# A change to a kernel

A Trainium2 kernel in raw Bass. Each change is traced through the code before it is run; then its result is given, and at the end why.

## The inputs

From the reference program:

~~~python
D_MODEL = 1024
BATCH = 1
SEQ = 256
DEPTH = 2
CONV_WIDTH = 512
CONV_HEADS = 8
CONV_HEAD_DIM = CONV_WIDTH // CONV_HEADS
CONV_K = 3
GMLP_WIDTH = 512
GMLP_HEADS = 4
GMLP_HEAD_DIM = GMLP_WIDTH // GMLP_HEADS
CHUNK = 128
MIX_WIDTH = CONV_WIDTH + GMLP_WIDTH
IN_PROJ_WIDTH = 3 * CONV_WIDTH + 2 * GMLP_WIDTH
D_FF_DENSE = 2816
N_EXPERTS = 8
TOP_K = 2
D_FF_EXPERT = 3584
N_DENSE = (DEPTH + 1) // 2
N_MOE = DEPTH // 2
ALPHA = (2 * DEPTH) ** 0.25
BETA = (8 * DEPTH) ** -0.25
LN_EPS = 1e-5
RMS_EPS = 1e-6
kernel_name = "hybrid_conv_sgu_moe_deepnorm"
_drawn_inputs = setup_inputs
def setup_inputs(seed: int = 0) -> dict:
    key = jax.random.key(seed)
    ks = jax.random.split(key, 24)
    n = jax.random.normal
    f32 = jnp.float32
    return {
        "x": n(ks[0], (BATCH, SEQ, D_MODEL), f32),
        "w_in": n(ks[1], (DEPTH, D_MODEL, IN_PROJ_WIDTH), f32) * D_MODEL ** -0.5,
        "conv_w": n(ks[2], (DEPTH, CONV_K, CONV_WIDTH), f32) * CONV_K ** -0.5,
        "v_g": 1.0 + 0.01 * n(ks[3], (DEPTH, GMLP_WIDTH), f32),
        "v_b": 0.01 * n(ks[4], (DEPTH, GMLP_WIDTH), f32),
        "w_s": n(ks[5], (DEPTH, GMLP_HEADS, CHUNK, CHUNK), f32) * CHUNK ** -0.5,
        "b_s": 1.0 + 0.01 * n(ks[6], (DEPTH, GMLP_HEADS, CHUNK), f32),
        "out_g": 1.0 + 0.01 * n(ks[7], (DEPTH, MIX_WIDTH), f32),
        "w_out": n(ks[8], (DEPTH, MIX_WIDTH, D_MODEL), f32) * (BETA * MIX_WIDTH ** -0.5),
        "ln1_g": 1.0 + 0.01 * n(ks[9], (DEPTH, D_MODEL), f32),
        "ln1_b": 0.01 * n(ks[10], (DEPTH, D_MODEL), f32),
        "ln2_g": 1.0 + 0.01 * n(ks[11], (DEPTH, D_MODEL), f32),
        "ln2_b": 0.01 * n(ks[12], (DEPTH, D_MODEL), f32),
        "w_gate": n(ks[13], (N_DENSE, D_MODEL, D_FF_DENSE), f32) * D_MODEL ** -0.5,
        "w_up": n(ks[14], (N_DENSE, D_MODEL, D_FF_DENSE), f32) * D_MODEL ** -0.5,
        "w_down": n(ks[15], (N_DENSE, D_FF_DENSE, D_MODEL), f32) * (BETA * D_FF_DENSE ** -0.5),
        "w_router": n(ks[16], (N_MOE, D_MODEL, N_EXPERTS), f32) * D_MODEL ** -0.5,
        "we_gate": n(ks[17], (N_MOE, N_EXPERTS, D_MODEL, D_FF_EXPERT), f32) * D_MODEL ** -0.5,
        "we_up": n(ks[18], (N_MOE, N_EXPERTS, D_MODEL, D_FF_EXPERT), f32) * D_MODEL ** -0.5,
        "we_down": n(ks[19], (N_MOE, N_EXPERTS, D_FF_EXPERT, D_MODEL), f32) * (BETA * D_FF_EXPERT ** -0.5),
    }
def setup_inputs(seed=0):
    import zlib
    import numpy as np
    out = dict(_drawn_inputs(seed))
    spreads = {}
    factors = {'v_g': 8.0,
     'v_b': 8.0,
     'b_s': 8.0,
     'out_g': 8.0,
     'ln1_g': 3.076,
     'ln1_b': 2.963,
     'ln2_g': 3.458,
     'ln2_b': 3.134}
    for name, (base, spread) in spreads.items():
        noise = np.random.default_rng([zlib.crc32(name.encode()), seed]).standard_normal(out[name].shape)
        drawn = base * np.exp(spread * noise) if base else spread * noise
        out[name] = __import__('jax').numpy.asarray(drawn.astype(out[name].dtype))
    for name, factor in factors.items():
        out[name] = (out[name] * factor).astype(out[name].dtype)
    return out
~~~

## The kernel

This version passes the check below. Parts that the changes do not touch are left out, as marked.

~~~python
import concourse.bass as bass
from concourse import mybir
from contextlib import ExitStack
P = 128
BANK = 512
DEPTH = 2
ALPHA = (2 * DEPTH) ** 0.25
LN_EPS = 1e-5
RMS_EPS = 1e-6
TINY = 2.0 ** -126
TOP_K = 2
def hybrid_trunk_kernel(nc, x_in, w_in, conv_w, v_g, v_b, w_s, b_s, out_g, w_out, ln1_g, ln1_b, ln2_g, ln2_b,
# ... lines 13 to 20 left out
    _, TOK, D = x_in.shape
    NT = TOK // P
    KD = D // P
    CW = conv_w.shape[2]
    TAPS = conv_w.shape[1]
    CB = CW // P
# ... lines 27 to 34 left out
    PARTS = 4
    HALF = 2 * P
    COL = 512
    MIX = 2 * 5 + 4
    GROUPS = FF_D // HALF
# ... lines 40 to 43 left out
    DENSE_AT = MIX
    MIX1_AT = DENSE_AT + 3 * GROUPS
# ... lines 46 to 59 left out
    with ctx:
        def sb(name, shape, dt=f32):
            return ctx.enter_context(nc.sbuf_tensor(name, shape, dt))
        def sem(name):
            return ctx.enter_context(nc.semaphore(name))
        raw = sb("raw", [P, RING, PIECE])
        w_hi = sb("w_hi", [P, PARTS, PIECE], f32r)
        w_lo = sb("w_lo", [P, PARTS, PIECE], f32r)
        x = sb("x", [P, NT, D])
        t_both = sb("t_both", [P, 2 * KD * TOK], f32r)
        a_hi = sb("a_hi", [P, KD * TOK], f32r)
        a_lo = sb("a_lo", [P, KD * TOK], f32r)
        pick = sb("pick", [P, NT, 2, P], f32r)
        ln_rows = sb("ln_rows", [P, 2, D])
# ... lines 74 to 80 stand in the diff
        chan_rows = sb("chan_rows", [N_CHAN, P])
        chan = sb("chan", [P, 64])
        wr = sb("wr", [P, KD, E])
        slot_iota = sb("slot_iota", [P, TOK])
        margin = sb("margin", [P, E, E])
        mask = sb("mask", [P, NT, E], f32r)
        small = sb("small", [P, 208])
# ... lines 88 to 91 left out
        with ExitStack() as mixers:
            def early(name, shape):
                return mixers.enter_context(nc.sbuf_tensor(name, shape, f32))
# ... lines 95 to 104 left out
        more_rows = sb("more_rows", [P, D])
        slot_rows = nc.dram_tensor("slot_rows", [(E - 1) * P, D], f32, kind="Internal").ap()
        token_rows = nc.dram_tensor("token_rows", [TOK, D], f32, kind="Internal").ap()
        v = work[:, 0:1024].rearrange("p (n c) -> p n c", n=NT)
        gmlp_sq = work[:, 0:1024].rearrange("p (c t) -> p c t", c=CB)
        cg = work[:, 1024:2048].rearrange("p (c t) -> p c t", c=CB)
# ... lines 111 to 117 stand in the diff
        ws_raw = y_work[:, 0:1024].rearrange("p (l s) -> p l s", s=P)
        silu_buf = y_work[:, 0:1024].rearrange("p (i c t) -> p i c t", i=2, c=2)
        h_buf = y_work[:, 1024:2048].rearrange("p (i c t) -> p i c t", i=2, c=2)
        silu_e = y_work[:, 0:1024].rearrange("p (i f) -> p i f", i=2)
# ... lines 122 to 128 left out
        squared = work[:, 3088:4112]
        before_whole, ones_whole = work[:, 3088:3216], work[:, 3216:3344]
        ids_whole = work[:, 3344:3344 + 2 * NT].rearrange("p (n i) -> p n i", n=NT)
        centred = y_work[:, :].rearrange("p (n d) -> p n d", n=NT)
# ... lines 133 to 143 left out
        stats = small[:, 0:12]
        mv = [small[:, 12:14], small[:, 14:16]]
        var_eps = small[:, 16:20]
# ... lines 147 to 149 left out
        eps_ln = small[:, 26:27]
        row_sums = small[:, 182:186]
        neg_mean = small[:, 186:188]
        squares = small[:, 188:190]
# ... lines 154 to 179 left out
        accp = ctx.enter_context(nc.psum_tensor("accp", [P, 4, BANK], f32))
        turn = ctx.enter_context(nc.psum_tensor("turn", [P, 4, BANK], f32))
# ... lines 182 to 187 left out
        slot_filled = [sem(f"slot_filled{i}") for i in range(RING)]
        rows_copied, h_turned = sem("rows_copied"), sem("h_turned")
        vrows_reloaded, ln_reloaded = sem("vrows_reloaded"), sem("ln_reloaded")
        hi_done, split_done, piece_used = sem("hi_done"), sem("split_done"), sem("piece_used")
        x_loaded = [[sem(f"x_loaded{n}{half}") for half in range(2)] for n in range(NT)]
        first_filled = [sem(f"first_filled{c}") for c in range(len(FIRST))]
        first_hi, first_split, v0_done = sem("first_hi"), sem("first_split"), sem("v0_done")
        ws_loaded, chan_loaded, vrows_loaded, bs_loaded, ln_loaded, wr_loaded = (
            sem(n) for n in ("ws_loaded", "chan_loaded", "vrows_loaded", "bs_loaded", "ln_loaded",
                             "wr_loaded"))
        ident_zero, ident_ready, consts_ready, before_ones, ws_masked, mean_conv_ready = (
            sem(n) for n in ("ident_zero", "ident_ready", "consts_ready", "before_ones", "ws_masked",
                             "mean_conv_ready"))
        x_transposed, ws_transposed, chan_transposed = sem("x_transposed"), sem("ws_transposed"), sem("chan_transposed")
        wsT_ready, chan_ready, xT_hi_ready, xT_ready = (
            sem(n) for n in ("wsT_ready", "chan_ready", "xT_hi_ready", "xT_ready"))
# ... lines 204 to 211 stand in the diff
            sem(n) for n in ("conv_mean", "gmlp_mean", "rms_log", "rms_ready", "y_normed", "y_hi_ready", "y_ready"))
        sum_done, ln_var, ln_rstd, ln_norm = (sem(n) for n in ("sum_done", "ln_var", "ln_rstd", "ln_norm"))
        centred_ready, rows_copied_dve = sem("centred_ready"), sem("rows_copied_dve")
        router_consts, consts_rounded, bias_summed, bias_spread, bias_ready, pos_kept = (
            sem(n) for n in ("router_consts", "consts_rounded", "bias_summed", "bias_spread", "bias_ready", "pos_kept"))
        silu_ready, h_whole, h_hi_ready, h_ready = (sem(n) for n in ("silu_ready", "h_whole", "h_hi_ready", "h_ready"))
        logits_done, gap_ready, gap_exp, mask_ready, pos_done, counts_ready, pick_ready, x_hi_ready, x_lo_ready = (
            sem(n) for n in ("logits_done", "gap_ready", "gap_exp", "mask_ready", "pos_done", "counts_ready",
                             "pick_ready", "x_hi_ready", "x_lo_ready"))
        gathered, xg_hi_ready, xg_lo_ready, xg_turned, xg_rounded, xg_done = (
            sem(n) for n in ("gathered", "xg_hi_ready", "xg_lo_ready", "xg_turned", "xg_rounded", "xg_done"))
        tokens_written, tokens_summed, tokens_known, tokens_loaded = (
            sem(n) for n in ("tokens_written", "tokens_summed", "tokens_known", "tokens_loaded"))
        slots_written, slots_read = sem("slots_written"), sem("slots_read")
        e_silu, e_h, e_hT, e_hT_hi, e_hT_lo, ys_kept, ys_written, scattered, acc_added = (
            sem(n) for n in ("e_silu", "e_h", "e_hT", "e_hT_hi", "e_hT_lo", "ys_kept", "ys_written", "scattered",
                             "acc_added"))
        rows_chosen, rows_loaded = sem("rows_chosen"), [sem(f"rows_loaded{k}") for k in range(TOP_K)]
        over_loaded, over_hi, over_split, over_used, over_pick, over_gathered, over_xg = (
            sem(n) for n in ("over_loaded", "over_hi", "over_split", "over_used", "over_pick", "over_gathered",
                             "over_xg"))
        over_silu, over_h, over_hT, over_hT_hi, over_hT_lo, over_ys_hi, over_ys, over_scattered, over_added = (
            sem(n) for n in ("over_silu", "over_h", "over_hT", "over_hT_hi", "over_hT_lo", "over_ys_hi", "over_ys",
                             "over_scattered", "over_added"))
        half_summed, last_ys_hi, last_ys = sem("half_summed"), sem("last_ys_hi"), sem("last_ys")
        row_mean, row_squares, out_scaled, out_ready = (
            sem(n) for n in ("row_mean", "row_squares", "out_scaled", "out_ready"))
        over_sums = sem("over_sums")
        out_written, dve_step = sem("out_written"), sem("dve_step")
# ... lines 241 to 247 left out
        def transposed(build, n, half=1):
            return 2 * (NT * build + n) + half + 1
# ... lines 250 to 268 left out
        def _(sp):
# ... lines 270 to 290 left out
            def small_inputs(i):
# ... lines 292 to 298 left out
                if i == 4:
                    for j, a in enumerate((ln1_g, ln1_b)):
                        sp.dma_start(ln_rows[:, j, :], a[0].partition_broadcast(P)).then_inc(ln_loaded, 16)
# ... lines 302 to 348 left out
        def _(pool):
            nc.gpsimd.memset(ident[:], 0.0).then_inc(ident_zero, 1)
            pool.wait_ge(ident_zero, 1)
            nc.gpsimd.affine_select(out=ident[:], in_=ident[:], compare_op=ALU.not_equal, fill=1.0, base=0,
                                    pattern=[[-1, P]], channel_multiplier=1).then_inc(ident_ready, 1)
# ... lines 354 to 360 stand in the diff
                nc.gpsimd.memset(ones_whole, 1.0)
                nc.gpsimd.iota(slot_iota[:], pattern=[[1, TOK]], base=0, channel_multiplier=0,
                               allow_small_or_imprecise_dtypes=True)
# ... lines 364 to 377 left out
            def layer_norm(number, following):
                for n in range(NT):
                    power(ln_var, ln_rstd, 2 + n, NT * number + n + 1)
                pool.wait_ge(ln_norm, transposed(number, 1, 1))
                for i, a in enumerate(following):
                    pool.dma_start(ln_rows[:, i, :], a.partition_broadcast(P)).then_inc(ln_reloaded, 16)
# ... lines 384 to 424 left out
        def _(act):
# ... lines 426 to 432 left out
            def split_hi(p):
                act.wait_ge(slot_filled[p % RING], 16 * fills(p))
                if p >= PARTS:
                    act.wait_ge(piece_used, upto(p - PARTS))
                nc.scalar.copy(w_hi[:, p % PARTS, :], raw[:, p % RING, :]).then_inc(hi_done, 1)
            def splits(first, last):
                for p in range(first, last + 1):
                    split_hi(p)
            def used(p):
                act.wait_ge(piece_used, upto(p))
            def round_xT(build, n, half, source):
                nc.scalar.copy(xT_hi[:, 4 * half:4 * half + 4, n * P:(n + 1) * P], source).then_inc(xT_hi_ready, 1)
            def round_tile(build, n):
                for half in range(2):
                    act.wait_ge(x_transposed, transposed(build, n, half))
                    round_xT(build, n, half, turn[:, 2 * n + half, :].rearrange("p (k t) -> p k t", t=P))
            def first_parts(p):
                for c, (piece, k0, k1) in enumerate(FIRST):
                    if piece == p:
# ... lines 452 to 457 stand in the diff
                first_parts(n)
            splits(2, 3)
            for l in range(DEPTH):
                at = l * MIX1_AT
# ... lines 462 to 468 left out
                for i in range(2):
# ... lines 470 to 472 left out
                    split_hi(at + 6 + i)
                splits(at + 8, at + 10)
                for i in range(2):
                    act.wait_ge(y_conv_raw, 2 * l + i + 1)
                    nc.scalar.activation(conv_sq[:, 2 * i:2 * i + 2, :], y[:, 2 * i:2 * i + 2, :],
# ... lines 478 to 484 stand in the diff
                def roots(group, mean_sem, means, buf):
                    for i in range(2):
                        act.wait_ge(mean_sem, 2 * l + i + 1)
                        nc.scalar.activation(buf[:, 2 * i:2 * i + 2, :], means[:, 2 * i:2 * i + 2, :],
                                             ACT.Ln, bias=eps_rms).then_inc(rms_log, 1)
                    for i in range(2):
                        act.wait_ge(rms_log, 4 * l + 2 * group + i + 1)
                        nc.scalar.activation(buf[:, 2 * i:2 * i + 2, :], buf[:, 2 * i:2 * i + 2, :], ACT.Exp,
                                             scale=-0.5).then_inc(rms_ready, 1)
                def round_y(group, i):
                    act.wait_ge(y_normed, 4 * l + 2 * group + i + 1)
                    c = CB * group + 2 * i
                    nc.scalar.copy(y_hi[:, c:c + 2, :], y[:, c:c + 2, :]).then_inc(y_hi_ready, 1)
                if l == 0:
                    act.wait_ge(consts_ready, 1)
# ... lines 500 to 503 left out
                for i in range(2):
                    used(at + 8 + i)
                    nc.scalar.activation(y[:, CB + 2 * i:CB + 2 * i + 2, :], turn_half[:, 2 * i:2 * i + 2, :],
                                         ACT.Gelu).then_inc(u_gelu, 1)
                    if i == 0:
                        split_hi(at + 12)
# ... lines 510 to 524 stand in the diff
                    for j in range(GROUPS):
                        p = DENSE_AT + 3 * j + 3
                        if j == 0:
                            used(dense_up(0))
                            nc.scalar.activation(silu_buf[:, 0], accp[:, 0:2, 0:HALF], ACT.Silu).then_inc(silu_ready, 1)
                            split_hi(p + 1)
                            act.wait_ge(h_turned, 1)
                            nc.scalar.copy(h_hi[:, 0], accp[:, 2, :].rearrange("p (b t) -> p b t", b=2)).then_inc(
# ... lines 533 to 536 left out
                        nc.scalar.copy(gate_rest, turn[:, 0:2, HALF:BANK]).then_inc(gate_copied, 1)
# ... lines 538 to 540 left out
                        if j < GROUPS - 1:
                            used(dense_up(j))
                            nc.scalar.copy(up_rest, turn[:, 2:4, HALF:BANK]).then_inc(up_copied, 1)
                            split_hi(p + 1)
# ... lines 545 to 564 stand in the diff
                                   turn[:, 2 * n + half, :].rearrange("p (k t) -> p k t", t=P)).then_inc(rows_copied, 1)
                if n:
                    split_hi(MOE_AT + 2)
                act.wait_ge(ln_norm, transposed(2, n, 1))
                nc.scalar.copy(x_hi[:, n, :], x[:, n, :]).then_inc(x_hi_ready, 1)
            split_hi(MOE_AT + 3)
            nc.scalar.preload_act_table(ACT.Exp)
            for b in range(4):
                act.wait_ge(gathered, b + 1)
                nc.scalar.copy(first_hi_tokens[:, 2 * b:2 * b + 2], pairs_hi[:, 2 * b:2 * b + 2]).then_inc(xg_hi_ready, 1)
# ... lines 575 to 577 left out
            def silu_step(i):
                used(step_at(i) + 1)
                nc.scalar.activation(silu_e[:, i % 2, :], turn[:, 2 * (i % 2), :], ACT.Silu).then_inc(e_silu, 1)
            def round_h(i):
                act.wait_ge(e_hT, i + 1)
                nc.scalar.copy(hT_hi[:], accp[:, 2, :]).then_inc(e_hT_hi, 1)
            def round_last_h():
                act.wait_ge(e_hT, N_STEPS)
                for half in range(2):
# ... lines 587 to 590 left out
                    nc.scalar.copy(hT_hi[:, cols], accp[:, 2, cols]).then_inc(e_hT_hi, 1)
            def keep_ys(e):
# ... lines 593 to 595 left out
                nc.scalar.copy(ys_rows[:], y_sum).then_inc(ys_kept, 1)
            def copy_pick():
                act.wait_ge(slots_written, 1)
                nc.scalar.copy(pickT[:, 1, :], accp[:, 3, TOK:2 * TOK]).then_inc(slots_read, 1)
            def round_tokens(e, half):
                act.wait_ge(xg_turned, half_of(e, half) + 1)
                nc.scalar.copy(xg_hi[e % 2][:, 4 * half:4 * half + 4, :], misc_tokens).then_inc(xg_rounded, 1)
# ... lines 603 to 640 left out
            def overflow(e):
# ... lines 642 to 656 left out
                for s in range(STEPS):
# ... lines 658 to 663 left out
                    nc.scalar.activation(silu_e[:, 0, :], turn[:, 0, :], ACT.Silu).then_inc(over_silu, 1)
                    act.wait_ge(over_hT, e * STEPS + (s + 1))
                    nc.scalar.copy(hT_hi[:], accp[:, 2, :]).then_inc(over_hT_hi, 1)
# ... lines 667 to 670 left out
                nc.scalar.copy(ys_hi[:], y_sum).then_inc(over_ys_hi, 1)
# ... lines 672 to 683 left out
        def _(dve):
            steps = [0]
            def step(ins):
                steps[0] += 1
                ins.then_inc(dve_step, 1)
                dve.wait_ge(dve_step, steps[0])
            def rest_of(out, whole, hi):
                return nc.vector.tensor_tensor(out, whole, hi.bitcast(f32), ALU.subtract)
            def split_lo(p):
                dve.wait_ge(hi_done, p - 1)
                rest_of(w_lo[:, p % PARTS, :], raw[:, p % RING, :], w_hi[:, p % PARTS, :]).then_inc(split_done, 1)
            def splits(first, last):
                for p in range(first, last + 1):
                    split_lo(p)
            def used(p):
                dve.wait_ge(piece_used, upto(p))
# ... lines 700 to 704 left out
            def rest_of_tile(build, n):
                for half in range(2):
                    rest_of_xT(build, n, half, turn[:, 2 * n + half, :].rearrange("p (k t) -> p k t", t=P))
            def statistics(rows_ap, n, at, width, eps, var_sem):
                for i in range(width // 512):
                    last = nc.vector.bn_stats(stats[:, 6 * i:6 * i + 6], rows_ap[:, i * 512:(i + 1) * 512])
                step(last)
                variance(n, at, width // 512, eps, var_sem)
# ... lines 713 to 781 stand in the diff
            def choose(e):
                for n in range(NT):
                    last = nc.vector.tensor_scalar(pick[:, n, e % 2, :], slot_iota[:, 0:P], slot_of[:, n, e:e + 1],
                                                   None, ALU.is_equal)
                last.then_inc(pick_ready, 1)
            step(nc.vector.memset(mean_conv[:].bitcast(f32), 0.0))
# ... lines 788 to 791 left out
            def first_part(c):
                p, k0, k1 = FIRST[c]
                dve.wait_ge(first_hi, c + 1)
                part = slice(k0 * HALF, k1 * HALF)
                rest_of(w_lo[:, p, part], raw[:, p, part], w_hi[:, p, part]).then_inc(first_split, 1)
# ... lines 797 to 805 left out
            for l in range(DEPTH):
# ... lines 807 to 809 left out
                for n in range(NT):
# ... lines 811 to 817 left out
                    nc.vector.tensor_tensor(v[:, n, :], v[:, n, :], v_rows[:, 1, :], ALU.add).then_inc(v_ready, 1)
# ... lines 819 to 824 left out
                for i in range(2):
# ... lines 826 to 828 left out
                    nc.vector.tensor_tensor(q[:, 2 * i:2 * i + 2, 2:], turn_half[:, 2 * i:2 * i + 2, :],
                                            cg[:, 2 * i:2 * i + 2, :], ALU.mult).then_inc(q_ready, 1)
# ... lines 831 to 837 left out
                for k in range(1, TAPS):
# ... lines 839 to 842 left out
                    step(last)
                split_lo(at + 9)
                for i in range(2):
                    used(at + 6 + i)
                    nc.vector.tensor_tensor(y[:, 2 * i:2 * i + 2, :], turn_half[:, 4 + 2 * i:6 + 2 * i, :],
                                            conv[:, 2 * i:2 * i + 2, :], ALU.mult).then_inc(y_conv_raw, 1)
# ... lines 849 to 856 stand in the diff
                    for i in range(2):
                        dve.wait_ge(rms_ready, 4 * l + 2 * group + i + 1)
                        for c in (2 * i, 2 * i + 1):
                            last = nc.vector.scalar_tensor_tensor(out=y[:, c0 + c, :], in0=y[:, c0 + c, :],
                                                                  scalar=out_g_col(l, c0 + c), in1=buf[:, c, :],
                                                                  op0=ALU.mult, op1=ALU.mult)
                        last.then_inc(y_normed, 1)
                def rest_of_y(group, i):
                    dve.wait_ge(y_hi_ready, 4 * l + 2 * group + i + 1)
                    c = CB * group + 2 * i
                    rest_of(y_lo[:, c:c + 2, :], y[:, c:c + 2, :], y_hi[:, c:c + 2, :]).then_inc(y_ready, 1)
# ... lines 868 to 878 left out
                rest_of_y(0, 1)
                dve.wait_ge(zb_ready, l + 1)
                for i in range(2):
# ... lines 882 to 893 stand in the diff
                    layer_norm(0, at + 13)
                    splits(DENSE_AT + 2, DENSE_AT + 3)
                    dve.wait_ge(router_consts, 1)
# ... lines 897 to 903 left out
                    nc.vector.tensor_reduce(bias_part, bias_terms.rearrange("p k e -> p e k"), X,
                                            ALU.add).then_inc(bias_summed, 1)
                    for j in range(GROUPS):
                        p = DENSE_AT + 3 * j + 3
                        if j:
                            dve.wait_ge(gate_copied, j)
                            nc.vector.tensor_tensor(silu_buf[:, j % 2], turn[:, 0:2, 0:HALF], gate_rest,
                                                    ALU.add).then_inc(gate_summed, 1)
                            split_lo(p)
                        if j == 0:
                            dve.wait_ge(silu_ready, 1)
                            used(dense_up(0))
                            nc.vector.tensor_tensor(h_buf[:, 0], accp[:, 0:2, HALF:BANK], silu_buf[:, 0],
                                                    ALU.mult).then_inc(h_whole, 1)
                        elif j < GROUPS - 1:
                            dve.wait_ge(up_copied, j)
                            nc.vector.tensor_tensor(h_buf[:, j % 2], turn[:, 2:4, 0:HALF], up_rest,
                                                    ALU.add).then_inc(up_summed, 1)
                            dve.wait_ge(silu_ready, j + 1)
                            dve.wait_ge(up_summed, j)
                            nc.vector.tensor_tensor(h_buf[:, j % 2], h_buf[:, j % 2], silu_buf[:, j % 2],
                                                    ALU.mult).then_inc(h_whole, 1)
                        else:
                            dve.wait_ge(silu_ready, j + 1)
                            used(dense_up(j))
                            nc.vector.tensor_tensor(h_buf[:, j % 2], turn_half[:, 4:6, :], silu_buf[:, j % 2],
                                                    ALU.mult).then_inc(h_whole, 1)
# ... lines 931 to 937 left out
                        rest_of(h_lo[:, j % 2], whole, h_hi[:, j % 2]).then_inc(h_ready, 1)
                        if j < GROUPS - 1:
                            split_lo(p + 2)
# ... lines 941 to 953 stand in the diff
            finish_tile(1)
            def low_rows(n, cols):
                dve.wait_ge(x_hi_ready, n + 1)
                rest_of(x_lo[:, n, cols], x[:, n, cols], x_hi[:, n, cols]).then_inc(x_lo_ready, 1)
# ... lines 958 to 983 left out
            nc.vector.scalar_tensor_tensor(out=slot_of[:, :, 0:E], in0=pos, scalar=1000.0, in1=chosen, op0=ALU.add,
                                           op1=ALU.mult).then_inc(pos_kept, 1)
# ... lines 986 to 999 left out
            nc.vector.tensor_reduce(gap, tmp_e, X, ALU.add).then_inc(gap_ready, 1)
# ... lines 1001 to 1076 left out
            def finish_experts(means):
                dve.wait_ge(acc_added, added(ALL_ROWS))
                def rest_of_sums(c):
                    cols = LAST[c]
                    dve.wait_ge(last_ys_hi, c + 1)
                    rest_of(ys_lo[:, cols], last_sum(cols), ys_hi[:, cols]).then_inc(last_ys, 1)
                def add_last(c, n, sums):
                    cols = LAST[c]
                    dve.wait_ge(scattered, NT * c + n + 1)
                    nc.vector.scalar_tensor_tensor(out=x[:, n, cols], in0=last_bank(n, cols),
                                                   scalar=combine[:, n, E - 1:E], in1=x[:, n, cols], op0=ALU.mult,
                                                   op1=ALU.add, accum_out=sums).then_inc(acc_added, 1)
# ... lines 1089 to 1098 left out
                for n in range(NT):
                    add_last(2, n, row_sums[:, 2 * n + 1:2 * n + 2])
                    if means:
                        dve.wait_ge(acc_added, added(ALL_ROWS + 2 * NT + n + 1))
                        negative_mean(n)
            def finish_rows():
# ... lines 1105 to 1111 stand in the diff
                    dve.wait_ge(out_scaled, n + 1)
                    dve.wait_ge(ln_rstd, NT * 3 + n + 1)
                    nc.vector.scalar_tensor_tensor(out=x[:, n, cols], in0=centred[:, n, cols],
                                                   scalar=rstd[:, 2 + n:3 + n], in1=ln_rows[:, 1, cols],
                                                   op0=ALU.mult, op1=ALU.add).then_inc(out_ready, 1)
            def overflow(e):
# ... lines 1118 to 1121 left out
                def rest_of_piece(j):
                    dve.wait_ge(over_hi, over_piece(e, j))
                    rest_of(w_lo[:, j % PARTS, :], raw[:, j % 2, :], w_hi[:, j % PARTS, :]).then_inc(over_split, 1)
                for s in range(STEPS):
# ... lines 1126 to 1129 left out
                    nc.vector.tensor_tensor(h_e[:, 0, :], turn[:, 1, :], silu_e[:, 0, :], ALU.mult).then_inc(over_h, 1)
                    dve.wait_ge(over_hT_hi, e * STEPS + (s + 1))
                    rest_of(hT_lo[:], accp[:, 2, :], hT_hi[:]).then_inc(over_hT_lo, 1)
# ... lines 1133 to 1135 left out
                rest_of(ys_lo[:], y_sum, ys_hi[:]).then_inc(over_ys, 1)
                for j, (n, half) in enumerate(SCATTER):
                    cols = slice(half * BANK, (half + 1) * BANK)
                    dve.wait_ge(over_scattered, e * 4 + (j + 1))
                    nc.vector.scalar_tensor_tensor(out=x[:, n, cols], in0=turn[:, j, :],
                                                   scalar=combine[:, n, ds(e, 1)], in1=x[:, n, cols], op0=ALU.mult,
                                                   op1=ALU.add).then_inc(over_added, 1)
# ... lines 1143 to 1148 left out
            with dve.Else():
# ... lines 1150 to 1153 left out
                for n in range(NT):
                    for c in range(2):
                        nc.vector.tensor_reduce(row_sums[:, 2 * n + c:2 * n + c + 1],
                                                x[:, n, c * BANK:(c + 1) * BANK], X, ALU.add).then_inc(over_sums, 1)
# ... lines 1158 to 1161 left out
        def _(pe):
# ... lines 1163 to 1169 left out
            def product(to, left, right, start, stop, **group):
                (lh, ll), (rh, rl) = left, right
                nc.tensor.matmul(to, lh, rh, start=start, stop=False, **group)
                nc.tensor.matmul(to, lh, rl, start=False, stop=False, **group)
                return nc.tensor.matmul(to, ll, rh, start=False, stop=stop, **group)
            def transpose_x(build, n):
                for half in range(2):
                    if build == 0:
                        pe.wait_ge(x_loaded[n][half], 16)
# ... lines 1179 to 1185 stand in the diff
                        last = nc.tensor.transpose(turn[:, 2 * n + half, k * P:(k + 1) * P], rows[:, n, cols], ident[:])
                    last.then_inc(x_transposed, 1)
                    if build == 3 and n:
                        keep_clock(1, 0)
            def tile_products(p, build, to, first_done=None):
# ... lines 1191 to 1269 left out
            def rows_product(n, half, wd, left, first, last_one, between=None):
                cols = slice(half * BANK, (half + 1) * BANK)
                for j in range(2):
                    if j and between is not None:
                        between()
                    last = product(accp[:, 2 * n + half, :], [a[:, j, n * P:(n + 1) * P] for a in left],
                                   [a[:, j, cols] for a in wd], first and j == 0, last_one and j == 1)
                return last
            def two_rows(p, left, first, between=None):
# ... lines 1279 to 1287 stand in the diff
                    for i, (p, left, ready) in enumerate(pieces):
                        if n == 0:
                            pe.wait_ge(*ready)
                        wd = split_rows(p)
                        for half in range(2):
                            turn_tile = (lambda: transpose_x(build, 0)) if n and i and half else None
                            last = rows_product(n, half, wd, left, False, i == 1, turn_tile)
                            if i and not (n and half):
                                last.then_inc(sum_done, 1)
# ... lines 1297 to 1313 left out
            for l in range(DEPTH):
# ... lines 1315 to 1335 left out
                two_blocks(at + 8, turn_half[:, 0:2, :])
                if l == 0:
                    pe.wait_ge(consts_ready, 1)
# ... lines 1339 to 1347 stand in the diff
                    pe.wait_ge(wsT_ready, 1)
                for h in range(HEADS):
                    for n in range(NT):
                        last = nc.tensor.matmul(acc_half[:, CB + h, n * P:(n + 1) * P], v[:, n, h * P:(h + 1) * P],
                                                wsT[:, l * HEADS + h, :], start=True, stop=True)
                last.then_inc(z_done, 1)
                two_blocks(at + 9, turn_half[:, 2:4, :])
# ... lines 1355 to 1362 stand in the diff
                for i in range(2):
                    pe.wait_ge(y_ready, 4 * l + i + 1)
                    two_rows(at + 10 + i, y_blocks(i), i == 0, None if i else gmlp_means)
# ... lines 1366 to 1581 left out
            def overflow(e):
# ... lines 1583 to 1587 left out
                for s in range(STEPS):
# ... lines 1589 to 1595 left out
                    for half in range(2):
                        pe.wait_ge(over_split, over_piece(e, 6 * s + 4 + half))
                        part = (6 * s + 4 + half) % PARTS
# ... lines 1599 to 1625 left out
~~~

## The check

Each version is built for the chip and then run in the instruction-level simulator with its race detector on. The run must end, and the outputs must be finite and agree with the reference within bounds. A version can fail by a data race, a semaphore race, a deadlock, NaN or inf, wrong values, a read of memory that it has not written, or a refusal by the build. The simulator fills memory that was never written with NaN and refuses most reads of bytes that still belong to an earlier tile. The race detector takes semaphore waits and drains, with what follows from them, as order. Queue order serves between TensorE's matmuls and transposes, except in the row-tile case below; on another engine it does not order a compute instruction's write after an earlier compute instruction's read, whatever the distance. It also counts as data races, when nothing orders them, two engines on one PSUM bank and 32-partition quadrant, reads included; two matmuls from different row tiles of one tiling mode into one bank and quadrant; and two Pool instructions in which different Q7 cores both read or both write the same 16 partitions, the cores being counted from each operand's start partition. A wait on an engine's compute instruction covers its earlier compute instructions. Most reads of SBUF or PSUM bytes last written under another tensor's name are refused, padding included.

## Change 1, to the kernel above

~~~diff
--- before.py
+++ after.py
@@ -74,7 +74,7 @@
         y_work = sb("y_work", [P, KD * TOK])
         ident = sb("ident", [P, P])
         mean_conv = sb("mean_conv", [P, P], f32r)
-        mean_gmlp = sb("mean_gmlp", [P, P])
+        mean_gmlp = sb("mean_gmlp", [P, P], f32r)
         before = sb("before", [P, P], f32r)
         ones = sb("ones", [P, P], f32r)
         N_CHAN = DEPTH * (TAPS * CB + KD) + KD
@@ -111,7 +111,7 @@
         conv = cg
         q = work[:, 2048:3080].rearrange("p (c t) -> p c t", c=CB)
         conv_sq = work[:, 2048:3072].rearrange("p (c t) -> p c t", c=CB)
-        conv_sq_hi, conv_sq_lo = (a[:, CB * TOK:].rearrange("p (c t) -> p c t", c=CB) for a in (a_hi, a_lo))
+        sq_hi, sq_lo = (a[:, CB * TOK:].rearrange("p (c t) -> p c t", c=CB) for a in (a_hi, a_lo))
         zb = work[:, 3088:4112].rearrange("p (h n t) -> p h n t", h=HEADS, n=NT)
         zb2 = work[:, 3088:4112].rearrange("p (c t) -> p c t", c=CB)
         y = y_work[:, :].rearrange("p (c t) -> p c t", c=KD)
@@ -204,8 +204,9 @@
         z_done, v_gelu, v_var, v_rstd, v_ready, cg_ready, q_ready, zb_ready, y_conv_raw = (
             sem(n) for n in ("z_done", "v_gelu", "v_var", "v_rstd", "v_ready", "cg_ready", "q_ready", "zb_ready",
                              "y_conv_raw"))
-        u_gelu, y_gmlp_raw, conv_square, conv_square_hi, conv_squared, gmlp_squared = (
-            sem(n) for n in ("u_gelu", "y_gmlp_raw", "conv_square", "conv_square_hi", "conv_squared", "gmlp_squared"))
+        u_gelu, y_gmlp_raw, conv_square, conv_square_hi, conv_squared, gmlp_square, gmlp_square_hi, gmlp_squared = (
+            sem(n) for n in ("u_gelu", "y_gmlp_raw", "conv_square", "conv_square_hi", "conv_squared", "gmlp_square",
+                             "gmlp_square_hi", "gmlp_squared"))
         gate_copied, gate_summed, up_copied, up_summed = (
             sem(n) for n in ("gate_copied", "gate_summed", "up_copied", "up_summed"))
         conv_mean, gmlp_mean, rms_log, rms_ready, y_normed, y_hi_ready, y_ready = (
@@ -354,7 +355,7 @@
             nc.gpsimd.memset(neg_half, -0.5)
             nc.gpsimd.memset(eps_rms, RMS_EPS)
             nc.gpsimd.memset(eps_ln, LN_EPS)
-            nc.gpsimd.memset(mean_gmlp[:], 1.0 / P).then_inc(consts_ready, 1)
+            nc.gpsimd.memset(mean_gmlp[:].bitcast(f32), 1.0 / P).then_inc(consts_ready, 1)
             pool.wait_ge(consts_ready, 1)
             def router_constants():
                 nc.gpsimd.memset(before_whole, 1.0)
@@ -452,6 +453,14 @@
                         act.wait_ge(first_filled[c], 16)
                         part = slice(k0 * HALF, k1 * HALF)
                         nc.scalar.copy(w_hi[:, p, part], raw[:, p, part]).then_inc(first_hi, 1)
+            def row_variance(number, n, to=squared):
+                i = NT * number + n + 1
+                act.wait_ge(row_mean, i)
+                nc.scalar.activation(to, x[:, n, :], ACT.Square, bias=neg_mean[:, n:n + 1],
+                                     accum_out=squares[:, n:n + 1]).then_inc(row_squares, 1)
+                act.wait_ge(row_squares, i)
+                nc.scalar.activation(var_eps[:, 2 + n:3 + n], squares[:, n:n + 1], ACT.Identity, bias=eps_ln,
+                                     scale=1.0 / D).then_inc(ln_var, 1)
             nc.scalar.preload_act_table(ACT.Gelu)
             for n in range(NT):
                 round_tile(0, n)
@@ -478,7 +487,7 @@
                                          ACT.Square).then_inc(conv_square, 1)
                 for i in range(2):
                     act.wait_ge(conv_square, 2 * l + i + 1)
-                    nc.scalar.copy(conv_sq_hi[:, 2 * i:2 * i + 2, :],
+                    nc.scalar.copy(sq_hi[:, 2 * i:2 * i + 2, :],
                                    conv_sq[:, 2 * i:2 * i + 2, :]).then_inc(conv_square_hi, 1)
                 split_hi(at + 11)
                 nc.scalar.preload_act_table(ACT.Ln)
@@ -510,15 +519,17 @@
                 for i in range(2):
                     act.wait_ge(y_gmlp_raw, 2 * l + i + 1)
                     nc.scalar.activation(gmlp_sq[:, 2 * i:2 * i + 2, :], y[:, CB + 2 * i:CB + 2 * i + 2, :],
-                                         ACT.Square).then_inc(gmlp_squared, 1)
+                                         ACT.Square).then_inc(gmlp_square, 1)
+                split_hi(at + 13)
                 nc.scalar.preload_act_table(ACT.Ln)
                 roots(1, gmlp_mean, turn_half[:, 4:8, :], zb2)
                 round_y(1, 0)
                 round_y(1, 1)
-                split_hi(at + 13)
                 splits(at + 14, at + 15)
                 if l == 0:
+                    row_variance(0, 0)
                     round_tile(1, 0)
+                    row_variance(0, 1)
                     splits(DENSE_AT + 2, DENSE_AT + 3)
                     round_tile(1, 1)
                     nc.scalar.preload_act_table(ACT.Silu)
@@ -545,20 +556,14 @@
                         act.wait_ge(h_whole, j + 1)
                         nc.scalar.copy(h_hi[:, j % 2], h_buf[:, j % 2]).then_inc(h_hi_ready, 1)
                         split_hi(p + 2 if j < GROUPS - 1 else p + 1)
+                    row_variance(1, 0)
                     round_tile(2, 0)
+                    row_variance(1, 1)
                     splits(MIX1_AT + 2, MIX1_AT + 3)
                     round_tile(2, 1)
                     nc.scalar.preload_act_table(ACT.Gelu)
-            def row_variance(number, n, to):
-                i = NT * (number - 2) + n + 1
-                act.wait_ge(row_mean, i)
-                nc.scalar.activation(to, x[:, n, :], ACT.Square, bias=neg_mean[:, n:n + 1],
-                                     accum_out=squares[:, n:n + 1]).then_inc(row_squares, 1)
-                act.wait_ge(row_squares, i)
-                nc.scalar.activation(var_eps[:, 2 + n:3 + n], squares[:, n:n + 1], ACT.Identity, bias=eps_ln,
-                                     scale=1.0 / D).then_inc(ln_var, 1)
             for n in range(NT):
-                row_variance(2, n, squared)
+                row_variance(2, n)
                 for half in range(n, 2):
                     act.wait_ge(x_transposed, transposed(3, n, half))
                     nc.scalar.copy(xT[:, 4 * half:4 * half + 4, n * P:(n + 1) * P],
@@ -713,69 +718,55 @@
             def variance(n, at, parts, eps, var_sem):
                 step(nc.vector.bn_aggr(mv[n], stats[:, 0:6 * parts]))
                 nc.vector.tensor_scalar_add(var_eps[:, at:at + 1], mv[n][:, 1:2], eps).then_inc(var_sem, 1)
+            def negative_mean(n):
+                nc.vector.tensor_scalar(neg_mean[:, n:n + 1], row_sums[:, 2 * n:2 * n + 1],
+                                        row_sums[:, 2 * n + 1:2 * n + 2], -1.0 / D, ALU.add, ALU.mult).then_inc(row_mean, 1)
+            def add_part(number, n, half, last_piece):
+                if n and half:
+                    used(last_piece)
+                else:
+                    dve.wait_ge(sum_done, 3 * number + 2 * n + half + 1)
+                if number:
+                    dve.wait_ge(ln_norm, transposed(number - 1, n, half))
+                cols = slice(half * BANK, (half + 1) * BANK)
+                step(nc.vector.scalar_tensor_tensor(out=x[:, n, cols], in0=x[:, n, cols], scalar=ALPHA,
+                                                    in1=accp[:, 2 * n + half, :], op0=ALU.mult, op1=ALU.add,
+                                                    accum_out=row_sums[:, 2 * n + half:2 * n + half + 1]))
+            def centre(number, n):
+                dve.wait_ge(row_mean, NT * number + n + 1)
+                for half in range(2):
+                    cols = slice(half * BANK, (half + 1) * BANK)
+                    nc.vector.scalar_tensor_tensor(out=centred[:, n, cols], in0=x[:, n, cols],
+                                                   scalar=neg_mean[:, n:n + 1], in1=ln_rows[:, 0, cols],
+                                                   op0=ALU.add, op1=ALU.mult).then_inc(centred_ready, 1)
             def layer_norm(number, last_piece):
-                def sums(n, half):
-                    if n and half:
-                        used(last_piece)
-                    else:
-                        dve.wait_ge(sum_done, 3 * number + 2 * n + half + 1)
-                    if number:
-                        dve.wait_ge(ln_norm, transposed(number - 1, n, half))
-                    cols = slice(half * BANK, (half + 1) * BANK)
-                    step(nc.vector.scalar_tensor_tensor(out=x[:, n, cols], in0=x[:, n, cols], scalar=ALPHA,
-                                                        in1=accp[:, 2 * n + half, :], op0=ALU.mult, op1=ALU.add))
-                    return nc.vector.bn_stats(stats[:, 6 * half:6 * half + 6], x[:, n, cols])
-                def normalise(n):
-                    for half in range(2):
-                        cols = slice(half * BANK, (half + 1) * BANK)
-                        last = nc.vector.scalar_tensor_tensor(out=x[:, n, cols], in0=x[:, n, cols],
-                                                              scalar=mv[n][:, 0:1], in1=ln_rows[:, 0, cols],
-                                                              op0=ALU.subtract, op1=ALU.mult)
-                    step(last)
+                def scale(n):
                     dve.wait_ge(ln_rstd, NT * number + n + 1)
                     for half in range(2):
+                        dve.wait_ge(centred_ready, 2 * (NT * number + n) + half + 1)
                         cols = slice(half * BANK, (half + 1) * BANK)
-                        nc.vector.scalar_tensor_tensor(out=x[:, n, cols], in0=x[:, n, cols],
+                        nc.vector.scalar_tensor_tensor(out=x[:, n, cols], in0=centred[:, n, cols],
                                                        scalar=rstd[:, 2 + n:3 + n], in1=ln_rows[:, 1, cols],
                                                        op0=ALU.mult, op1=ALU.add).then_inc(ln_norm, 1)
                 def rest_of_half(half):
                     rest_of_xT(number + 1, 0, half, turn[:, half, :].rearrange("p (k t) -> p k t", t=P))
                 dve.wait_ge(*((ln_reloaded, 32 * number) if number else (ln_loaded, 32)))
-                sums(0, 0)
-                step(sums(0, 1))
-                variance(0, 2, 2, LN_EPS, ln_var)
-                normalise(0)
-                sums(1, 0)
+                add_part(number, 0, 0, last_piece)
+                add_part(number, 0, 1, last_piece)
+                negative_mean(0)
+                centre(number, 0)
+                scale(0)
+                add_part(number, 1, 0, last_piece)
+                add_part(number, 1, 1, last_piece)
+                negative_mean(1)
                 rest_of_half(0)
-                step(sums(1, 1))
-                variance(1, 3, 2, LN_EPS, ln_var)
+                centre(number, 1)
                 rest_of_half(1)
-                normalise(1)
+                scale(1)
                 split_lo(last_piece + 2)
                 rest_of_tile(number + 1, 1)
-            def negative_mean(n):
-                nc.vector.tensor_scalar(neg_mean[:, n:n + 1], row_sums[:, 2 * n:2 * n + 1],
-                                        row_sums[:, 2 * n + 1:2 * n + 2], -1.0 / D, ALU.add, ALU.mult).then_inc(row_mean, 1)
-            def router_sum(n, half):
-                if n and half:
-                    used(MIX1_AT + 13)
-                else:
-                    dve.wait_ge(sum_done, 3 * 2 + 2 * n + half + 1)
-                dve.wait_ge(ln_norm, transposed(1, n, half))
-                cols = slice(half * BANK, (half + 1) * BANK)
-                step(nc.vector.scalar_tensor_tensor(out=x[:, n, cols], in0=x[:, n, cols], scalar=ALPHA,
-                                                    in1=accp[:, 2 * n + half, :], op0=ALU.mult, op1=ALU.add,
-                                                    accum_out=row_sums[:, 2 * n + half:2 * n + half + 1]))
-            def centre(n):
-                negative_mean(n)
-                dve.wait_ge(row_mean, n + 1)
-                for half in range(2):
-                    cols = slice(half * BANK, (half + 1) * BANK)
-                    nc.vector.scalar_tensor_tensor(out=centred[:, n, cols], in0=x[:, n, cols],
-                                                   scalar=neg_mean[:, n:n + 1], in1=ln_rows[:, 0, cols],
-                                                   op0=ALU.add, op1=ALU.mult).then_inc(centred_ready, 1)
             def finish_tile(n):
-                dve.wait_ge(centred_ready, 2 * n + 2)
+                dve.wait_ge(centred_ready, 2 * (NT * 2 + n) + 2)
                 dve.wait_ge(ln_rstd, NT * 2 + n + 1)
                 nc.vector.scalar_tensor_tensor(out=x[:, n, :], in0=centred[:, n, :], scalar=rstd[:, 2 + n:3 + n],
                                                in1=ln_rows[:, 1, :], op0=ALU.mult, op1=ALU.add).then_inc(ln_norm, 2)
@@ -849,8 +840,8 @@
                 split_lo(at + 10)
                 for i in range(2):
                     dve.wait_ge(conv_square_hi, 2 * l + i + 1)
-                    rest_of(conv_sq_lo[:, 2 * i:2 * i + 2, :], conv_sq[:, 2 * i:2 * i + 2, :],
-                            conv_sq_hi[:, 2 * i:2 * i + 2, :]).then_inc(conv_squared, 1)
+                    rest_of(sq_lo[:, 2 * i:2 * i + 2, :], conv_sq[:, 2 * i:2 * i + 2, :],
+                            sq_hi[:, 2 * i:2 * i + 2, :]).then_inc(conv_squared, 1)
                 split_lo(at + 11)
                 def over_rms(group, buf):
                     c0 = CB * group
@@ -882,12 +873,19 @@
                     dve.wait_ge(u_gelu, 2 * l + i + 1)
                     nc.vector.tensor_tensor(y[:, CB + 2 * i:CB + 2 * i + 2, :], y[:, CB + 2 * i:CB + 2 * i + 2, :],
                                             zb2[:, 2 * i:2 * i + 2, :], ALU.mult).then_inc(y_gmlp_raw, 1)
-                split_lo(at + 12)
-                dve.wait_ge(y_gmlp_raw, 2 * l + 2)
+                    dve.wait_ge(y_gmlp_raw, 2 * l + i + 1)
+                    nc.vector.tensor_tensor(sq_hi[:, 2 * i:2 * i + 2, :], y[:, CB + 2 * i:CB + 2 * i + 2, :],
+                                            y[:, CB + 2 * i:CB + 2 * i + 2, :], ALU.mult).then_inc(gmlp_square_hi, 1)
+                for i in range(2):
+                    dve.wait_ge(gmlp_square, 2 * l + i + 1)
+                    dve.wait_ge(gmlp_square_hi, 2 * l + i + 1)
+                    rest_of(sq_lo[:, 2 * i:2 * i + 2, :], gmlp_sq[:, 2 * i:2 * i + 2, :],
+                            sq_hi[:, 2 * i:2 * i + 2, :]).then_inc(gmlp_squared, 1)
+                splits(at + 12, at + 13)
                 over_rms(1, zb2)
                 rest_of_y(1, 0)
                 rest_of_y(1, 1)
-                splits(at + 13, at + 14)
+                split_lo(at + 14)
                 if l:
                     split_lo(at + 15)
                 else:
@@ -941,13 +939,15 @@
                     layer_norm(1, MIX1_AT - 1)
                     splits(MIX1_AT + 2, MIX1_AT + 3)
             dve.wait_ge(ln_reloaded, 32 * 2)
-            router_sum(0, 0)
-            router_sum(0, 1)
-            centre(0)
-            router_sum(1, 0)
+            add_part(2, 0, 0, MIX1_AT + 13)
+            add_part(2, 0, 1, MIX1_AT + 13)
+            negative_mean(0)
+            centre(2, 0)
+            add_part(2, 1, 0, MIX1_AT + 13)
             finish_tile(0)
-            router_sum(1, 1)
-            centre(1)
+            add_part(2, 1, 1, MIX1_AT + 13)
+            negative_mean(1)
+            centre(2, 1)
             dve.wait_ge(x_transposed, transposed(3, 1, 0))
             nc.vector.tensor_copy(xT[:, 0:4, P:2 * P],
                                   turn[:, 2, :].rearrange("p (k t) -> p k t", t=P)).then_inc(rows_copied_dve, 1)
@@ -1105,7 +1105,7 @@
                 dve.wait_ge(ln_reloaded, 32 * 3)
                 dve.wait_ge(e_hT, N_STEPS)
                 for n in range(NT):
-                    dve.wait_ge(row_mean, NT + n + 1)
+                    dve.wait_ge(row_mean, NT * 3 + n + 1)
                     nc.vector.scalar_tensor_tensor(out=centred[:, n, :], in0=x[:, n, :], scalar=neg_mean[:, n:n + 1],
                                                    in1=ln_rows[:, 0, :], op0=ALU.add, op1=ALU.mult).then_inc(out_scaled, 1)
                 for n, cols in ((0, slice(0, D)), (1, slice(0, BANK)), (1, slice(BANK, D))):
@@ -1179,7 +1179,7 @@
                     elif build < 3:
                         pe.wait_ge(ln_norm, transposed(build - 1, n, half))
                     else:
-                        pe.wait_ge(centred_ready, 2 * n + half + 1)
+                        pe.wait_ge(centred_ready, 2 * (NT * 2 + n) + half + 1)
                     rows = centred if build == 3 else x
                     for k in range(4):
                         cols = slice((4 * half + k) * P, (4 * half + k + 1) * P)
@@ -1279,9 +1279,9 @@
                 wd = split_rows(p)
                 for n in range(NT):
                     for half in range(2):
+                        if between and n and half:
+                            between()
                         last = rows_product(n, half, wd, left, first, False)
-                    if between and n == 0:
-                        between()
                 last.then_inc(piece_used, 1)
             def last_rows(pieces, build):
                 for n in range(NT):
@@ -1339,9 +1339,9 @@
                     pe.wait_ge(mean_conv_ready, 1)
                 for b in range(2):
                     pe.wait_ge(conv_squared, 2 * l + b + 1)
-                    for part in (conv_sq_hi, conv_sq_lo):
+                    for part in (sq_hi, sq_lo):
                         last = nc.tensor.matmul(accp[:, b, :], mean_conv[:], part[:, 2 * b:2 * b + 2, :].rearrange(
-                            "p c t -> p (c t)"), start=(part is conv_sq_hi), stop=(part is conv_sq_lo))
+                            "p c t -> p (c t)"), start=(part is sq_hi), stop=(part is sq_lo))
                     last.then_inc(conv_mean, 1)
                 pe.wait_ge(v_ready, NT * (l + 1))
                 if l == 0:
@@ -1355,8 +1355,10 @@
                 def gmlp_means():
                     for b in range(2):
                         pe.wait_ge(gmlp_squared, 2 * l + b + 1)
-                        nc.tensor.matmul(turn[:, 2 + b, :], mean_gmlp[:], gmlp_sq[:, 2 * b:2 * b + 2, :].rearrange(
-                            "p c t -> p (c t)"), start=True, stop=True).then_inc(gmlp_mean, 1)
+                        for part in (sq_hi, sq_lo):
+                            last = nc.tensor.matmul(turn[:, 2 + b, :], mean_gmlp[:], part[:, 2 * b:2 * b + 2, :].rearrange(
+                                "p c t -> p (c t)"), start=(part is sq_hi), stop=(part is sq_lo))
+                        last.then_inc(gmlp_mean, 1)
                 pe.wait_ge(zb_ready, l + 1)
                 def y_blocks(i):
                     return y_hi[:, 2 * i:2 * i + 2, :], y_lo[:, 2 * i:2 * i + 2, :]
~~~

### Trace

1. Hunks in order.
 - `mean_gmlp` becomes f32r, with its memset through a bitcast.
 - `conv_sq_hi/lo` are renamed `sq_hi/lo` (upper halves of `a_hi`, `a_lo`).
 - New semaphores `gmlp_square` and `gmlp_square_hi`.
 - ACT's `row_variance` moves up, counts by `NT * number` and also serves layer norms 0 and 1, writing `squared` (work 3088:4112).
 - ACT's `split_hi(at + 13)` moves ahead of `roots`.
 - DVE's `layer_norm` uses `add_part`, `negative_mean`, `centre` and `scale`, going through `centred` (`y_work`).
 - DVE builds `sq_hi`/`sq_lo` for the gmlp squares; the `at+12`, `at+13` splits move.
 - Thresholds on `row_mean` and `centred_ready` are shifted.
 - PE calls `between` before the last `rows_product`; `gmlp_means` runs two f32r matmuls per block.

2. `mean_gmlp`: 1/128 is a power of two, so rounding to f32r changes nothing. `mean_conv` is also memset through `.bitcast(f32)`. Both matmul operands are now f32r. PE waits `consts_ready` at l=0 before this use. Closed.

3. Does DVE's gmlp write of `sq_hi` race with the conv means' reads? PE's conv matmuls increment `conv_mean`; ACT's `roots(0)` waits for both values before its Exps; DVE's `over_rms(0, ...)` waits `rms_ready`, and the gmlp loop follows `rest_of_y(0, 1)`, which needs `y_hi_ready` from ACT after `y_normed`. DVE's own conv reads of `sq_hi` precede `conv_squared`, hence `conv_mean`. So the write follows all earlier readers by semaphores, not only by queue order.

4. Values and producers: DVE waits `y_gmlp_raw >= 2*l+i+1`, then writes the rounded y*y. ACT writes `gmlp_sq` and increments `gmlp_square`. DVE waits both for i=0,1 (l=0: 1,2; l=1: 3,4), subtracts and increments `gmlp_squared`. Any small difference between the engines' squares goes into `sq_lo`. PE's wait on `gmlp_squared` covers DVE's earlier `sq_hi` write. hi plus lo restores the fp32 square, so the mean is sound.

5. `y_hi` is indexed to blocks 4..7 for group 1; if it views `a_hi`, it covers `sq_hi`. Can `round_y(1,0)` overwrite it while PE reads block b=1? ACT's first `roots` loop waits `gmlp_mean` 2l+1 and 2l+2 before either Exp, so ACT has waited for both blocks before `round_y`. `y_lo` is written by DVE after `y_hi_ready`, later still. No overlap remains.

6. Could the new order deadlock? ACT does both gmlp Squares, then `split_hi(at + 13)`, needing the piece `at+9` used and the raw slot filled. PE used `at+9` before the u gelu. DVE's `split_lo(at+12)` now follows `gmlp_squared`, but `at+9` to `at+11` were split earlier, so a slot reuse for `at+13` at any ring of two or more needs no later piece. PE stops in `between` at n=1, half=1 of `at+10`; nothing in the gmlp chain waits for `at+10`. The interposed matmuls go to `turn` banks 2 and 3, while the open sums are in `accp`. No cycle.

7. Layer norm 0 by hand. PE signals `sum_done` 1, 2 for tile 0. DVE's two `add_part` calls are stepped, then `negative_mean(0)` gives `row_mean`=1. ACT's `row_variance(0,0)` waits 1, gives `row_squares`=1, then `ln_var`=1; Pool gives `ln_rstd`=1; DVE's `scale(0)` raises `ln_norm` to 2. PE, inside its last product, transposes tile 0; ACT rounds it, then waits `row_mean`=2. DVE's `add_part(0,1,1)` waits the last piece, which PE ends after those transposes. `rest_of_half(0)` needs only the rounding of tile 0. Then `scale(1)` waits `ln_rstd`=2, available after `row_variance(0,1)`. Everything proceeds; layer norm 1 repeats with 3 and 4.

8. Counts: `centred_ready` gains 4 per norm: 4, 8, then 9..12; PE waits 2*(4+n)+half+1 = 9,10,11,12 and `finish_tile` waits 10 and 12. `row_mean` reaches 6 after norm 2, and `finish_rows` waits 7, 8. A call with number 3 gives 7, 8 in `row_variance` too. Its omitted call cannot be read, but its old formula already needed 3 there. Consistent.

9. `x` and `neg_mean` hazards: `scale` overwrites x after `ln_rstd`, which follows ACT's Square of x, and after `centred_ready` for that half. `neg_mean` for norm 1 is written after norm 0's `ln_rstd`, so ACT's read is over; DVE's reads are covered by `centred_ready`. `row_sums` reuse follows `row_mean`. Pool reloads `ln_rows` after the final `ln_norm`. `bias=eps_ln` is set before `consts_ready`, which ACT waits at l=0.

10. `centred` covers all of `y_work`. In norm 0 it overwrites `y`: DVE's `rest_of_y` reads lead to `y_ready`, PE's products and `sum_done`, waited in `add_part`; ACT's reads lead to `y_hi_ready`. In norm 1 it overwrites `silu_buf` and `h_buf`: `h_ready` feeds PE and its `sum_done`. ACT's later write of `silu_buf[:, 0]` waits `used(dense_up(0))`, after PE has transposed the normalised x, hence after `scale` read `centred`. All ordered.

11. `squared` at work 3088:4112 overlaps `zb2`, `before_whole`, `ones_whole` and `ids_whole`. `zb2`: its last DVE readers precede the `y_normed` that ACT waited. The two Squares are separated by `row_squares`. The router constants are the open question: Pool memsets `before_whole`, and DVE waits `router_consts` only after `layer_norm(0, at + 13)`. If Pool fills them after its own `layer_norm(0)`, both `ln_var` waits order the fill after ACT's Squares. If it fills them earlier, they collide with the Squares. Pool's call is in omitted lines, so it cannot be decided here. In norm 1, DVE's reads of the constants precede `row_mean` 3 on the same engine, so that write is ordered.

12. Forecast. The riskiest new access with printed order is DVE's reuse of `sq_hi`, closed by `rms_ready` for the earlier reads and by both `gmlp_mean` waits for the later overwrite. The residual doubt is ACT's `squared` write in norm 0 against Pool's constants, whose order lies in unseen lines. No printed line shows a fault, so a pass is expected, with a data race as the main alternative.

Verdict before the run: it passes the check (chance of passing: 71 in 100).

### Result

The version passed the check.

## Why change 1 passed

A near version failed with a data race:

~~~text
RaceCondition: Single-core race (core 0)
WRITE(y_work) without proper synchronization with prior op READ(y_work) which is PE instruction #2174, but this WRITE is only synchronized with PE instructions through #2152.
Prior Instruction I-7719 :  PE Matmult wait:S[centred_ready]>=1 out=[dt.float32@turn_set:[[2048, 128], [1, 128]]] in=[dt.float32@ident_set:[[128, 128], [1, 128]], dt.float32@y_work_set:[[2048, 128], [1, 128]]] start_tensor_calc=True stop_tensor_calc=True is_transpose=True tile_size=(128, 128) tile_position=(0, 0) 
[cut]
~~~

From that version to this one:

~~~diff
--- before.py
+++ after.py
@@ -1180,5 +1180,5 @@
                         pe.wait_ge(ln_norm, transposed(build - 1, n, half))
                     else:
-                        pe.wait_ge(centred_ready, 2 * n + half + 1)
+                        pe.wait_ge(centred_ready, 2 * (NT * 2 + n) + half + 1)
                     rows = centred if build == 3 else x
                     for k in range(4):
~~~

The place that could most easily break is PE's transpose build 3, which reads `centred`, a view of `y_work`. Before the change only the router norm incremented `centred_ready`, so `2 * n + half + 1` was right. Now `centre` increments it in norms 0 and 1 too, four times per norm, so it stands at 8 before norm 2 begins. The passing version waits `2 * (NT * 2 + n) + half + 1`, which is 9 to 12 and can be met only by norm 2's own increments.

The near version kept `2 * n + half + 1`. Its message shows a PE transpose of `y_work` with `wait:S[centred_ready]>=1`, a value already reached in norm 0. That read was therefore not tied to norm 2's write of `centred`, and a `y_work` write was found synchronized with PE only through #2152, while the read is #2174. The writing instruction is cut from the message; it is likely one of norm 2's `centre` writes.

The deciding rule comes from the code and the message: where a wait on a counting semaphore is to show a phase's own work, its threshold must exceed the count reached by the increments made for earlier phases. The same shift keeps `finish_tile` (10 and 12) and `row_mean` (7 and 8) right.

On a chip. No chip run of this version is shown, and a pass in the simulator leaves that open.

The trace in hindsight. The forecast was right. Step 8 decided it: it recounts `centred_ready` as "4, 8, then 9..12" and matches PE's waits, the very line the near version lacked. Step 12 names another access, the reuse of `sq_hi`, as riskiest; that one is closed by its waits, but the run points at `centred_ready`. Step 11 rested on left-out lines for Pool's constants; the pass settles that doubt for the simulator's detector. Step 8's call with number 3 and step 5's assumption about where `y_hi` lies also rested on unprinted lines, and the pass agrees with them.

To carry over. When a change makes earlier phases increment a semaphore that a later phase already waits on, recount every wait on it, on every engine, so that none can be met by an earlier phase's increments.
